# A change to a kernel

A Trainium2 kernel in raw Bass. Each change is traced through the code before it is run; then its result is given, and at the end why.

## The inputs

From the reference program:

~~~python
D_MODEL = 2048
BATCH = 1
SEQ = 256
DEPTH = 1
MIX_WIDTH = D_MODEL
POOL_WIDTH = MIX_WIDTH // 2
POOL_WINDOWS = (2, 4, 8, 16)
POOL_GROUP = POOL_WIDTH // len(POOL_WINDOWS)
ATTN_WIDTH = MIX_WIDTH - POOL_WIDTH
HEAD_DIM = 128
N_HEADS = ATTN_WIDTH // HEAD_DIM
DILATED_PATTERNS = ((128, 1), (512, 4), (2048, 16))
MAX_WINDOW = max(w for w, _ in DILATED_PATTERNS)
Q_BLOCK = 128
IN_WIDTH = POOL_WIDTH + 3 * ATTN_WIDTH
D_FF = 4 * D_MODEL
NORM_EPS = 1e-6
N_MEM = 256
D_MIX = D_MODEL
D_DELTA = D_MIX // 2
D_CONV = D_MIX - D_DELTA
DN_HEADS = 8
DN_HEAD_DIM = D_DELTA // DN_HEADS
DN_CONV_W = 4
DN_CHUNK = 64
CF_CONV_W = 31
XA_HEADS = 4
XA_HEAD_DIM = D_MODEL // XA_HEADS
D_FF_2 = 4 * D_MODEL
EPS = 1e-6
D_IN = 4 * D_DELTA + 2 * DN_HEADS + 2 * D_CONV
_drawn_inputs = setup_inputs
def setup_inputs(seed=0):
    out = dict(first_inputs(seed))
    for name, value in second_inputs(seed + 1).items():
        if name != "x":
            out[name + "_2"] = value
    return out
def setup_inputs(seed=0):
    import zlib
    import numpy as np
    out = dict(_drawn_inputs(seed))
    spreads = {}
    factors = {'norm_mix_g_2': 3.596,
     'dn_norm_g_2': 8.0,
     'cf_dw_b_2': 3.221,
     'cf_ln_g_2': 20.3,
     'cf_ln_b_2': 23.556,
     'norm_xa_g_2': 8.0,
     'norm_mem_g_2': 8.0,
     'norm_mlp_g_2': 12.62,
     'norm_final_g_2': 22.649}
    for name, (base, spread) in spreads.items():
        noise = np.random.default_rng([zlib.crc32(name.encode()), seed]).standard_normal(out[name].shape)
        drawn = base * np.exp(spread * noise) if base else spread * noise
        out[name] = __import__('jax').numpy.asarray(drawn.astype(out[name].dtype))
    for name, factor in factors.items():
        out[name] = (out[name] * factor).astype(out[name].dtype)
    return out
~~~

## The kernel

This version passes the check below. Parts that the changes do not touch are left out, as marked.

~~~python
from contextlib import ExitStack
import numpy as np
import concourse.bass as bass
from concourse import mybir
F32 = mybir.dt.float32
F32R = mybir.dt.float32r
ACT = mybir.ActivationFunctionType
ALU = mybir.AluOpType
AX_X = mybir.AxisListType.X
P = 128
T = 256
TT = T // P
D = 2048
KT = D // P
FF = 4 * D
HALF = FF // 2
HK = HALF // P
EPS = 1e-6
COLS = 1024
BANK = 512
STEP = 2
# ... lines 22 to 24 left out
SIDE = 32
HEADS = 8
HD = 128
CHUNK = 64
# ... lines 29 to 33 left out
XHEADS = 4
XHD = D // XHEADS
XDT = XHD // P
# ... lines 37 to 42 left out
    same = (i[:, None] // CHUNK) == (i[None, :] // CHUNK)
# ... lines 44 to 72 left out
        self.eng, self.sem, self.n = eng, sem, 0
# ... lines 74 to 78 left out
def build(nc, x, mem, vectors, squares, alibi, pool_avg, w_in, pool_w, pool_scale, w_out, w_up, w_down,
          final_g, w_in2, a_log, dt_bias, w_out2, wq, wk, wv, wo, w1, w2, final_g2, out):
    ctx = ExitStack()
    with ctx:
        def sem(name):
            return ctx.enter_context(nc.semaphore(name))
# ... lines 85 to 87 left out
        def at(name, shape, where, dtype=F32):
            return nc.alloc_sbuf_tensor_at(name, shape, dtype, offset=base + int(where * KB))
        X = at("residual", [P, TT, D], 0)
        HHI = at("stationary_hi", [P, KT, T], 16, F32R)
        HLO = at("stationary_lo", [P, KT, T], 32, F32R)
# ... lines 93 to 151 left out
        rden = small("rden", [P, 2, 2])
# ... lines 153 to 175 left out
        XT = units_at("inverse_t", 3)
# ... lines 177 to 180 left out
        KBG = at("k_beta_decayed", [P, TT, HEADS, HD], slot(0))
        U = at("u", [P, TT, HEADS, HD], slot(5))
        WT = at("w_t", [P, HEADS, T], slot(7))
# ... lines 184 to 220 left out
        KV = at("kv", [P, 4, TT, COLS], slot(1))
        V_0, K_0, K_1, V_1 = (KV[:, n] for n in range(4))
        KXT = at("kx_t", [P, KT, T], slot(8))
        QX = at("qx", [P, TT, D], slot(5))
        QXT = at("qx_t", [P, KT, T], slot(2))
        PX = at("probs", [P, 2, TT, T], slot(7))
        PXT = at("xprobs_t", [P, 2, TT, T], slot(7) + 4)
        ps = ctx.enter_context(nc.psum_tensor("ps", [P, 8, BANK], F32))
# ... lines 229 to 264 left out
        ht_hi = sem("ht_hi")
        ht_lo = sem("ht_lo")
# ... lines 267 to 346 left out
        c_sq_summed = sem("c_sq_summed")
        c_var = sem("c_var")
        c_rstd = sem("c_rstd")
# ... lines 350 to 355 stand in the diff
        ws_done = sem("ws_done")
        vn_ready = sem("vn_ready")
        qs_ready = sem("qs_ready")
# ... lines 359 to 369 left out
        kx_ready = sem("kx_ready")
        xscored = sem("xscored")
        xmax = sem("xmax")
# ... lines 373 to 380 stand in the diff
        S_MLP, P_MLP = S_OUT + 2 * PS, P_OUT + 2
        HALF_STEPS = 4 * PS + 2 * (HK // STEP)
        HALF_PASSES = 6
# ... lines 384 to 396 left out
        (H_IN, H_OUT, H_MLP, H_IN2, H_MEM, H_OUT2, H_XQ, H_XO, H_MLP2) = range(9)
# ... lines 398 to 429 left out
        def wait_used(eng, name):
# ... lines 431 to 444 left out
            else:
                h, half = name
                eng.wait_ge(ht_hi, KT * h + KT // 2 * (half + 1))
                eng.wait_ge(ht_lo, KT * h + KT // 2 * (half + 1))
# ... lines 449 to 472 left out
            tokens = [i for i in ALL if i not in BY_POOL.get(name, ())]
            move(eng, name, tokens, hidden_landed, moved(name)[0] - 64 * len(tokens))
        def move_by_pool(eng, name):
# ... lines 476 to 482 stand in the diff
        def gain(k):
            return VEC[:, k // P, k % P:k % P + 1]
        def rstd_of(n, t):
# ... lines 486 to 500 left out
        def _(sp):
# ... lines 502 to 507 left out
            def load_pass(s0, w, c0, first=0, behind=None, move=None):
                for k in range(PS):
                    load(s0 + k, blocks(w)[(first + k) % PS, :, :, c0:c0 + COLS])
                    if k == behind:
                        move()
            def load_x(n, first, end):
                cols = slice(first * P, end * P)
                sp.dma_start(X[:, :, cols], x.rearrange("(t p) d -> p t d", p=P)[:, :, cols]).then_inc(x_landed[n], 16)
            def load_mlp(m, s0, p_m, h, up, down):
                rows = down.rearrange("(h s j p) n -> h s p j n", h=2, j=STEP, p=P)
                for half in range(2):
                    h0, p0, q0 = s0 + half * HALF_STEPS, p_m + half * HALF_PASSES, 8 * m + 4 * half
                    for p in range(4):
                        c0 = half * HALF + p * COLS
                        for k in range(PS):
                            load(h0 + p * PS + k, blocks(up)[k, :, :, c0:c0 + COLS])
# ... lines 524 to 527 left out
                    for d in range(2):
                        for k in range(HK // STEP):
                            load(h0 + 4 * PS + d * (HK // STEP) + k, rows[half, k, :, :, d * COLS:(d + 1) * COLS])
# ... lines 531 to 586 left out
        def _(pool):
# ... lines 588 to 596 left out
            def root(n, width, power=None, times=None):
                cols = slice(TT * n, TT * n + TT)
# ... lines 599 to 648 left out
            move_by_pool(pool, "mm0")
            move_by_pool(pool, "mm1")
            move_by_pool(pool, "gl")
# ... lines 652 to 658 stand in the diff
                pool.tensor_tensor(SD[:], ST[:], egl[:, n, :].unsqueeze(2).broadcast_to([P, HEADS, HD]), ALU.mult).then_inc(sd_ready, 1)
            pool.wait_ge(osq_ready, 1)
            own.mark(pool.tensor_scalar(osum[:], osum[:], 1.0 / HD, EPS, ALU.mult, ALU.add))
# ... lines 662 to 681 left out
            for t in range(TT):
                col = slice(TT * N_F2 + t, TT * N_F2 + t + 1)
# ... lines 684 to 693 left out
        def _(pe):
# ... lines 695 to 702 left out
            def turn8(src, half, group):
                turn_tiles(src, KT // 2 * half, KT // 2 * (half + 1), group)
# ... lines 705 to 711 left out
            def stationary(h, k=KT):
                pe.wait_ge(ht_hi, KT * h + k)
                pe.wait_ge(ht_lo, KT * h + k)
# ... lines 715 to 741 left out
            def as_it_comes(s, t):
                for j in range(STEP):
                    k = STEP * s + j
                    xh = HHI[:, k, t * P:(t + 1) * P]
                    xl = HLO[:, k, t * P:(t + 1) * P]
                    if t == 0:
                        pe.wait_ge(ht_hi, k + 1)
# ... lines 749 to 754 left out
                    if t == 0:
                        pe.wait_ge(ht_lo, k + 1)
# ... lines 757 to 795 left out
            def mlp(m, s_m, p_m, h):
                pe.wait_ge(ht_lo, KT * h + KT // 2)
# ... lines 798 to 822 left out
            def during_wq_in(k, j):
# ... lines 824 to 826 left out
                elif (k, j) == (6, 0):
                    pe.wait_ge(ht_lo, KT * H_IN + KT)
# ... lines 829 to 831 left out
                elif (k, j) == (2, 0):
                    pe.wait_ge(x_landed[0], 32)
                    pe.wait_ge(ht_lo, KT * H_IN + KT // 2)
# ... lines 835 to 912 left out
            pe.wait_ge(ht_lo, KT * H_OUT + KT // 2)
# ... lines 914 to 928 left out
            def during_q(k, j):
                if (k, j) == (PS - 2, 0):
                    stationary(H_IN2)
                    pe.wait_ge(ba_split, 2)
                    for f in range(KT):
                        if f:
                            pe.matmul(ps[0:NBA, 4, 0:T], BAW[:, f, 0:NBA], HLO[:, f, :], start=False, stop=False)
                        last = pe.matmul(ps[0:2 * NBA, 4, 0:T], BAW[:, f, :], HHI[:, f, :], start=f == 0, stop=f == KT - 1)
                        if f == 0:
                            pe.matmul(ps[0:NBA, 4, 0:T], BAW[:, f, 0:NBA], HLO[:, f, :], start=False, stop=False)
# ... lines 939 to 944 left out
            def during_k(k, j):
                if (k, j) == (5, 0):
# ... lines 947 to 952 left out
                    for n in range(T // CHUNK):
                        r = CHUNK * (n % 2)
                        last = pe.matmul(ps[:, n % 2, 32 + n // 2 * HEADS:32 + (n // 2 + 1) * HEADS], ONES[r:r + CHUNK, :],
                                         gate[r:r + CHUNK, n // 2, :], start=True, stop=True)
# ... lines 957 to 966 left out
            def during_ga(k, j):
# ... lines 968 to 986 left out
                elif k == 6:
                    pe.wait_ge(qk2_ready, 3)
                    for n in range(U16):
                        for r in (0, CHUNK):
                            u = (n + r // CHUNK * HEADS) % U16
                            t, h = u // HEADS, u % HEADS
                            tokens = slice(t * P + r, t * P + r + CHUNK)
                            last = pe.matmul(ps[r:r + CHUNK, 4 + u // 4, (u % 4) * P:(u % 4 + 1) * P],
# ... lines 995 to 1010 left out
            def during_wk0(k, j):
                if j:
                    return
                if k == 4:
                    pe.wait_ge(v_ready, 1)
                    for u in range(U16):
                        t, h = u // HEADS, u % HEADS
                        last = pe.matmul(ps[:, 4 + u // 4, (u % 4) * P:(u % 4 + 1) * P], XT[:, u, :], VTOK[:, t, h * HD:(h + 1) * HD], start=True, stop=True)
                    last.then_inc(uw_done, 1)
                elif k == 5:
                    pe.wait_ge(uw_ready, 1)
# ... lines 1022 to 1030 stand in the diff
                n = k // 2
                t, r = n // 2, CHUNK * (n % 2)
                rows = slice(r, r + CHUNK)
                if k == 0:
                    return
                if k % 2 == 0:
# ... lines 1037 to 1040 left out
                    other = slice(CHUNK - r, P - r)
                    for h in range(HEADS):
                        tokens = slice(t * P + r, t * P + r + CHUNK)
                        pe.matmul(ps[rows, 4 + h // 4, (h % 4) * P:(h % 4 + 1) * P], WT[:, h, tokens], ST[:, h, :], start=True, stop=True)
                        last = pe.matmul(ps[other, 6 + h // 4, (h % 4) * P:(h % 4 + 1) * P], QT2[:, h, tokens], ST[:, h, :], start=True, stop=True)
                    last.then_inc(ws_done, 1)
                else:
                    pe.wait_ge(kdec_ready, 1)
                    if n == 0:
                        pe.wait_ge(uw_ready, 2)
# ... lines 1051 to 1053 left out
                    if n + 1 < T // CHUNK:
                        for h in range(HEADS):
                            last = pe.matmul(ps[:, 4 + h // 4, (h % 4) * P:(h % 4 + 1) * P], KTOK[rows, t, h * HD:(h + 1) * HD], U[rows, t, h, :], start=True, stop=True)
# ... lines 1057 to 1061 left out
            def during_wv1(k, j):
                if (k, j) == (6, 0):
                    left(P_KV + 2)
                    pe.wait_ge(o_final, TT)
                    turn8(lambda k, t: O[:, t, k, :], 0, 1)
# ... lines 1067 to 1083 left out
            pe.wait_ge(ht_lo, KT * H_IN2 + KT // 2)
# ... lines 1085 to 1103 left out
            pe.wait_ge(ht_lo, KT * H_OUT2 + KT // 2)
            gemm_pass(S_OUT2, P_OUT2, during_out0, H_OUT2)
            gemm_pass(S_OUT2 + PS, P_OUT2 + 1)
            pe.wait_ge(ht_lo, KT * H_XQ + KT // 2)
            gemm_pass(S_Q, P_Q, None, H_XQ)
            def xscores(h, b0):
                for q in range(TT):
                    for d in range(XDT):
                        last = pe.matmul(ps[:, b0 + h % 2, q * T:(q + 1) * T], QXT[:, XDT * h + d, q * P:(q + 1) * P],
# ... lines 1113 to 1133 stand in the diff
                    left(P_Q)
                    turn_rows(lambda c, t: QX[:, t, c * P:(c + 1) * P], 1, kx_turned)
                elif k == 3:
# ... lines 1137 to 1145 left out
            def during_wo0(k, j):
                if (k, j) == (0, 1):
                    left(P_Q + 1)
                    turn_rows(lambda c, t: QX[:, t, COLS + c * P:COLS + (c + 1) * P], 0, kx_turned)
# ... lines 1150 to 1153 left out
                elif (k, j) == (2, 0):
                    xturn(2, 0)
                    xturn(3, 0)
# ... lines 1157 to 1162 stand in the diff
            gemm_pass(S_O + PS, P_O + 1)
            mlp(1, S_MLP2, P_MLP2, H_MLP2)
            last_two_steps(S_END - 2)
        @block.scalar
        def _(act):
            own = Own(act, act_own)
            def split_next(s):
# ... lines 1170 to 1175 left out
                act.activation(WHI[:, s % NSPLIT], RAW[:, s % NRAW], ACT.Copy).then_inc(hi_ready, 1)
# ... lines 1177 to 1179 left out
            def split_turned(h, g, half, group):
                split_tiles(h, g, KT // 2 * half, KT // 2 * (half + 1), group)
            def split_tiles(h, g, first, end, group):
                for k in range(first, end):
                    act.wait_ge(turned, TURNED[h] + k // 2 + 1)
                    v = ps[:, 4 * group + (k % 8) // 2, (k % 2) * T:(k % 2 + 1) * T]
                    if g is None:
                        act.activation(HHI[:, k, :], v, ACT.Copy).then_inc(ht_hi, 1)
                    else:
                        act.activation(HHI[:, k, :], v, ACT.Copy, scale=gain(g(k))).then_inc(ht_hi, 1)
            def split_blocks(h, g0, half):
                wait_landed(act, (h, half))
                for m in range(KT // 2):
                    k = KT // 2 * half + m
                    act.activation(HHI[:, k, :].rearrange("p (j r) -> p j r", r=SIDE),
                                   blocks_of((h, half))[1][:, :, :, m, :].rearrange("p t i r -> p (t i) r"), ACT.Copy, scale=gain(g0 + k)).then_inc(ht_hi, 1)
            def left(s_end, p, t, dst, func=ACT.Copy, norm=None):
# ... lines 1197 to 1209 left out
            def mlp(m, s_m, p_m, norm, h, g_of):
                for half in range(2):
                    s0, p0, q0 = s_m + half * HALF_STEPS, p_m + half * HALF_PASSES, 8 * m + 4 * half
                    def hidden_hi(p):
                        act.wait_ge(hidden_squared, q0 + p + 1)
                        for t in range(TT):
                            act.activation(AHI[:, 8 * p:8 * p + 8, t * P:(t + 1) * P].rearrange("p m (i r) -> p m i r", r=SIDE),
                                           RS[:, t].rearrange("p i m r -> p m i r"), ACT.Copy).then_inc(at_hi, 1)
# ... lines 1218 to 1239 left out
            def turned_probs(h):
# ... lines 1241 to 1244 left out
                act.activation(PT1[:, s, :], ps[:, 2 + s, 0:NS], ACT.Copy).then_inc(pt_ready, 1)
            act.dma_start(X[:, :, 0:T], x.rearrange("(t p) d -> p t d", p=P)[:, :, 0:T]).then_inc(x_landed[0], 16)
            act.wait_ge(halves_ready, 1)
            act.activation(table_warm[:], halves[:, 0:1], ACT.Copy)
            act.wait_ge(vec_ready, 1)
            split_tiles(H_IN, lambda k: G_IN + k, 0, STEP, 1)
            act.wait_ge(first_landed, 16)
            act.activation(WHI[:, 0, 0], RAW[:, 0, 0], ACT.Copy).then_inc(first_hi, 1)
            act.wait_ge(raw_landed[0], 16)
            act.activation(WHI[:, 0, 1], RAW[:, 0, 1], ACT.Copy).then_inc(hi_ready, 1)
            split_tiles(H_IN, lambda k: G_IN + k, STEP, 2 * STEP, 1)
            for n in range(4):
                for k in range(PS):
# ... lines 1258 to 1268 left out
                    elif n in (1, 2) and k == 5:
                        wait_landed(act, ("aq", "ak")[n - 1])
                        act.activation((QT, KTT)[n - 1][:].rearrange("p h (j r) -> p h j r", r=SIDE),
                                       RS_U[:].rearrange("p t i m r -> p m (t i) r"), ACT.Copy).then_inc((qt_ready, kt_ready)[n - 1], 1)
# ... lines 1273 to 1287 left out
            for n in range(2):
                for k in range(PS):
                    if n > 0 or k >= AHEAD:
                        split_next(S_OUT + n * PS + k)
                    if (n, k) == (0, 2):
                        act.wait_ge(pooled, 1)
                        act.activation(DT[:].rearrange("p h t -> p (h t)"), ps[:, 4:8, :].rearrange("p b n -> p (b n)"), ACT.Copy).then_inc(pooled_ready, 1)
# ... lines 1295 to 1306 left out
            act.activation(BAW[:, :, 0:NBA], BARAW[:], ACT.Copy).then_inc(ba_split, 1)
            flat_low = ps[:, 0:4, :].rearrange("p b n -> p (b n)")
            flat_high = ps[:, 4:8, :].rearrange("p b n -> p (b n)")
            def conv_load(n):
# ... lines 1311 to 1314 left out
                act.activation(CIN[:, :, CONV - 1:].rearrange("p c (j r) -> p c j r", r=SIDE), RS[:].rearrange("p t i m r -> p m (t i) r"), ACT.Copy).then_inc(cin_ready, 1)
# ... lines 1316 to 1318 left out
            def back_store(n, dst):
                wait_landed(act, ("bq", None, "bv")[n])
                act.activation(dst[:, 0, :].rearrange("p (h i c) -> p h i c", h=HEADS, c=SIDE),
                               (RS_BQ, None, RS_BV)[n][:, :, 0].rearrange("p i h c -> p h i c"), ACT.Copy).then_inc(sec0, 1)
            def conv_store(dst, group):
                act.wait_ge(conv_back, 1)
                act.activation(dst[:, 0, :], ps[:, 4 * group:4 * group + 2, :].rearrange("p b n -> p (b n)"), ACT.Copy).then_inc(sec0, 1)
# ... lines 1326 to 1341 left out
            for k in range(PS):
# ... lines 1343 to 1354 left out
                elif k == 5:
                    act.wait_ge(gate_summed, 1)
                    act.activation(egl[:].rearrange("p (t b) h -> p b t h", b=2), ps[:, 0:2, 32:48].rearrange("p b (t h) -> p b t h", h=HEADS), ACT.Exp)
                    act.activation(gcs[:].rearrange("p t h -> p (t h)"), ps[:, 0, 0:U16], ACT.Copy).then_inc(gcs_ready, 1)
# ... lines 1359 to 1365 left out
            for k in range(PS):
# ... lines 1367 to 1371 left out
                elif k in (4, 5):
                    if k == 4:
                        act.wait_ge(rows_ready, 1)
                        act.activation(GROWS[0:U16, :], ps[0:U16, 4, 0:P], ACT.Copy).then_inc(diag_ready, 1)
# ... lines 1376 to 1394 left out
            for k in range(PS):
# ... lines 1396 to 1399 left out
                if k in (2, 3, 4):
                    act.wait_ge(qk2_turned, k - 1)
                    dst = (QT2, KT2[:], KBT)[k - 2]
                    act.activation(dst.rearrange("p h t -> p (h t)"), flat_high, ACT.Copy).then_inc(qk2_ready, 1)
# ... lines 1404 to 1408 left out
            def split_memory(n):
                for k in MEMORY_TILES[n]:
# ... lines 1411 to 1413 left out
                    act.activation(HHI[:, k, :].rearrange("p (j r) -> p j r", r=SIDE), RS_M[2 * k // KT][:, :, :, k % (KT // 2), :].rearrange("p t i r -> p (t i) r"),
                                   ACT.Copy, scale=gain(G_MEM + k)).then_inc(ht_hi, 1)
            for k in range(PS):
# ... lines 1417 to 1419 left out
                elif k == LEVELS:
                    act.wait_ge(w_done, k - 1)
                    act.wait_ge(xw_done, k - 2)
                    act.activation(WL[:], of_level(4), ACT.Copy).then_inc(inv_a, 1)
                    act.wait_ge(inv_done, 1)
                    act.wait_ge(inv_b, 1)
                    for r in (0, CHUNK):
                        rows, cols = slice(r, r + SIDE), slice(r + SIDE, r + CHUNK)
                        last = act.activation(XT[rows, 0:PAIRS, cols], of_level(6)[rows],
                                              ACT.Copy, scale=-1.0)
                    last.then_inc(inv_a, 1)
                split_memory(k)
            for k in range(PS):
# ... lines 1433 to 1438 left out
                elif k == 2:
                    wait_landed(act, "gl")
                    act.wait_ge(pad31_ready, 1)
                    act.activation(CIN31[:, :, DW - 1:].rearrange("p c (j r) -> p c j r", r=SIDE), RS_U[:].rearrange("p t i m r -> p m (t i) r"), ACT.Copy).then_inc(c31_in, 1)
                elif k == 3:
                    act.wait_ge(c31_in, 1)
                    act.wait_ge(bke_ready, 1)
                    for t in range(TT):
                        for h in range(HEADS):
                            last = act.activation(KBG[:, t, h, :], KTOK[:, t, h * HD:(h + 1) * HD], ACT.Copy, scale=bke[:, t, h:h + 1])
                    last.then_inc(kbg_ready, 1)
                elif k == 4:
# ... lines 1451 to 1458 stand in the diff
                    for t in range(TT):
                        for h in range(HEADS):
                            v = KTOK[:, t, h * HD:(h + 1) * HD]
                            last = act.activation(v, v, ACT.Copy, scale=kd[:, t, h:h + 1])
                    last.then_inc(kdec_ready, 1)
            for k in range(PS):
# ... lines 1465 to 1468 left out
                if k == 1:
                    act.wait_ge(state_done, 1)
                    act.activation(ST[:], ps[:, 4:6, :].rearrange("p b (h d) -> p (b h) d", d=HD), ACT.Copy).then_inc(state_ready, 1)
                elif k == 3:
                    act.wait_ge(attn_done, 1)
                    act.activation(O[0:CHUNK, 0], ps[0:CHUNK, 6:8, :].rearrange("p b (h d) -> p (b h) d", d=HD), ACT.Copy).then_inc(qs_ready, 1)
                elif k % 2 == 0 and k:
                    n = k // 2
                    t, rows = n // 2, slice(CHUNK * (n % 2), CHUNK * (n % 2) + CHUNK)
                    other = slice(CHUNK - rows.start, P - rows.start)
                    act.wait_ge(ws_done, n)
                    act.activation(O[rows, t], ps[other, 6:8, :].rearrange("p b (h d) -> p (b h) d", d=HD), ACT.Copy).then_inc(qs_ready, 1)
            for k in range(PS):
# ... lines 1482 to 1494 left out
                if k in (5, 6):
                    t = k - 5
                    for h in range(HEADS):
                        u = t * HEADS + h
                        last = act.activation(O[:, t, h, :], O[:, t, h, :], ACT.Copy, scale=orst[:, u:u + 1])
                    last.then_inc(o_final, 1)
            for k in range(PS):
                split_next(S_KV + 3 * PS + k)
                if k == 0:
                    for t in range(TT):
                        left(S_KV + 3 * PS, P_KV + 2, t, V_0[:, t, :])
                elif k == 6:
                    split_turned(H_OUT2, lambda k: G_DN, 0, 1)
            for k in range(PS):
                split_next(S_OUT2 + k)
                if k == 0:
                    left(S_OUT2, P_KV + 3, 0, V_1[:, 0, :])
# ... lines 1512 to 1515 left out
                elif k in (3, 4):
                    act.wait_ge(c_final, k - 2)
                    for c in range(4 * k - 12, 4 * k - 8):
                        act.activation(CS[:, c, :], COUT31[:, c, :], ACT.Silu, scale=dw_vec(1, c), bias=dw_vec(2, c)).then_inc(cs_ready, 1)
                        act.wait_ge(cs_ready, c + 1)
                        act.activation(HHI[:, HEADS + c, :], CS[:, c, :], ACT.Copy).then_inc(ht_hi, 1)
            for k in range(PS):
                split_next(S_OUT2 + PS + k)
                if k in (1, 3):
                    n = (k - 1) // 2
                    wait_landed(act, ("xk0", "xk1")[n])
                    act.activation(KXT[:, 8 * n:8 * n + 8, :].rearrange("p h (j r) -> p h j r", r=SIDE),
                                   (RS_XQ, RS_U)[n][:].rearrange("p t i m r -> p m (t i) r"), ACT.Copy).then_inc(kx_ready, 1)
                elif k == 6:
                    split_blocks(H_XQ, G_XQ, 0)
            def xprobs_of(h, b0):
                s = h % 2
                act.wait_ge(xmax, h + 1)
                if h >= 2:
                    act.wait_ge(xturned, h - 1)
                for q in range(TT):
# ... lines 1537 to 1552 stand in the diff
                    split_next(S_Q + n * PS + k)
                    if (n, k) == (0, 1):
                        act.wait_ge(out1, P_OUT2 + 2)
# ... lines 1556 to 1558 left out
                    elif (n, k) == (1, 0):
                        left(S_Q + PS, P_Q, 0, QX[:, 0, 0:COLS], norm=N_XQ)
                    elif (n, k) == (1, 2):
                        act.wait_ge(kx_turned, 1)
                        act.activation(QXT[:, 0:8, :].rearrange("p k t -> p (k t)"), flat_high, ACT.Copy).then_inc(kx_ready, 1)
                    elif (n, k) == (1, 4):
                        xprobs_of(0, 4)
                        xprobs_of(1, 4)
# ... lines 1567 to 1577 stand in the diff
                for k in range(PS):
                    if n > 0 or k >= AHEAD:
                        split_next(S_O + n * PS + k)
                    if (n, k) == (0, 1):
                        xprobs_of(2, 0)
                        xprobs_of(3, 0)
                    elif (n, k) == (0, 2):
# ... lines 1585 to 1592 stand in the diff
            mlp(1, S_MLP2, P_MLP2, N_MLP2, H_MLP2, G_MLP2)
            def square_last(t, c):
                act.wait_ge(last_added, 2 * t + c + 1)
                act.activation(ps[:, 2 * t + c, :], X[:, t, COLS + c * BANK:COLS + (c + 1) * BANK], ACT.Square,
                               accum_out=ss_last[:, t, c:c + 1]).then_inc(last_sq, 1)
            def scale_early(t, c):
# ... lines 1599 to 1601 left out
                act.activation(v, v, ACT.Copy, scale=rstd_of(N_F2, t)).then_inc(early_final, 1)
# ... lines 1603 to 1613 left out
        def _(dve):
            own = Own(dve, dve_own)
            def split_next(s):
# ... lines 1617 to 1620 left out
                dve.tensor_tensor(WLO[:, s % NRAW], RAW[:, s % NRAW], WHI[:, s % NSPLIT].bitcast(F32), ALU.subtract).then_inc(lo_ready, 1)
            def split_turned(h, g, half, group):
                split_tiles(h, g, KT // 2 * half, KT // 2 * (half + 1), group)
            def split_tiles(h, g, first, end, group):
                for k in range(first, end):
                    dve.wait_ge(ht_hi, KT * h + k // 2 * 2 + 2)
                    v = ps[:, 4 * group + (k % 8) // 2, (k % 2) * T:(k % 2 + 1) * T]
                    if g is None:
                        dve.tensor_tensor(HLO[:, k, :], v, HHI[:, k, :].bitcast(F32), ALU.subtract).then_inc(ht_lo, 1)
                    else:
                        dve.scalar_tensor_tensor(HLO[:, k, :], v, gain(g(k)), HHI[:, k, :].bitcast(F32), ALU.mult, ALU.subtract).then_inc(ht_lo, 1)
            def turn(name, rows, p):
                if name in RT_AFTER:
                    wait_landed(dve, RT_AFTER[name])
                for t, o in enumerate((out0, out1)):
                    dve.wait_ge(o, p + 1)
                    dve.transpose(blocks_of(name)[0][:, t, :].rearrange("p (g m r) -> p g m r", g=P // SIDE, r=SIDE),
                                  rows[:, t, :].rearrange("p (m g r) -> p g m r", g=P // SIDE, r=SIDE)).then_inc(blocks_turned, 1)
# ... lines 1639 to 1647 left out
            def split_blocks(h, g0, half):
                for m in range(KT // 2):
                    k = KT // 2 * half + m
                    dve.wait_ge(ht_hi, KT * h + k // 2 * 2 + 2)
                    dve.scalar_tensor_tensor(HLO[:, k, :].rearrange("p (j r) -> p j r", r=SIDE),
                                             blocks_of((h, half))[1][:, :, :, m, :].rearrange("p t i r -> p (t i) r"), gain(g0 + k),
                                             HHI[:, k, :].bitcast(F32).rearrange("p (j r) -> p j r", r=SIDE),
                                             ALU.mult, ALU.subtract).then_inc(ht_lo, 1)
# ... lines 1656 to 1663 left out
            def add_residual(s_end, p, c0):
                for t, o in enumerate((out0, out1)):
# ... lines 1666 to 1670 left out
                    v = X[:, t, c0:c0 + COLS]
# ... lines 1672 to 1675 left out
            def add_scaled(s_end, p, c0, norm):
                dve.wait_ge(rstd_ready, norm + 1)
                for t, o in enumerate((out0, out1)):
# ... lines 1679 to 1683 left out
                    v = X[:, t, c0:c0 + COLS]
# ... lines 1685 to 1688 left out
            def mlp(m, s_m, p_m, norm, h, g_of):
                for half in range(2):
# ... lines 1691 to 1706 left out
                    def hidden_lo(p):
                        for t in range(TT):
                            dve.wait_ge(at_hi, TT * (q0 + p) + t + 1)
                            tiles = slice(8 * p, 8 * p + 8), slice(t * P, (t + 1) * P)
                            dve.tensor_tensor(ALO[:, tiles[0], tiles[1]].rearrange("p m (i r) -> p m i r", r=SIDE),
                                              RS[:, t].rearrange("p i m r -> p m i r"),
                                              AHI[:, tiles[0], tiles[1]].bitcast(F32).rearrange("p m (i r) -> p m i r", r=SIDE), ALU.subtract).then_inc(at_lo, 1)
# ... lines 1714 to 1776 left out
            dve.tensor_tensor(WLO[:, 0, 0], RAW[:, 0, 0], WHI[:, 0, 0].bitcast(F32), ALU.subtract).then_inc(first_lo, 1)
            dve.wait_ge(hi_ready, 1)
            dve.tensor_tensor(WLO[:, 0, 1], RAW[:, 0, 1], WHI[:, 0, 1].bitcast(F32), ALU.subtract).then_inc(lo_ready, 1)
# ... lines 1780 to 1834 left out
            dve.tensor_tensor(BAW[:, :, NBA:], BARAW[:], BAW[:, :, 0:NBA].bitcast(F32), ALU.subtract).then_inc(ba_split, 1)
# ... lines 1836 to 1938 left out
            for k in range(PS):
# ... lines 1940 to 1950 left out
                elif 3 <= k < 3 + CONV:
                    if k == 6:
                        dve.wait_ge(gcs_ready, 1)
                        dve.tensor_tensor(kd[:].rearrange("p t h -> p (t h)"), ps[:, 0, 16:16 + U16], gcs[:].rearrange("p t h -> p (t h)"), ALU.subtract).then_inc(kd_sub, 1)
# ... lines 1955 to 1986 left out
            for k in range(PS):
# ... lines 1988 to 2008 left out
                elif k in (6, 7):
# ... lines 2010 to 2013 left out
                    dve.tensor_tensor(dst[:].rearrange("p u (b c) -> p u b c", c=CHUNK), grams.unsqueeze(2).broadcast_to([P, U16, 2, CHUNK]),
                                      DEC[:].rearrange("p u (b c) -> p u b c", c=CHUNK), ALU.mult).then_inc(gram_ready, 1)
                    if k == 7:
# ... lines 2017 to 2021 left out
                        for g in range(P // SIDE):
                            rows = slice(g * SIDE, (g + 1) * SIDE)
# ... lines 2024 to 2028 left out
            def split_memory(n):
                for k in MEMORY_TILES[n]:
                    dve.wait_ge(ht_hi, KT * H_MEM + k // 2 * 2 + 2)
                    dve.wait_ge(w_used, S_IN2 + 5 * PS + k // STEP + 1)
                    dve.scalar_tensor_tensor(HLO[:, k, :].rearrange("p (j r) -> p j r", r=SIDE),
                                             RS_M[2 * k // KT][:, :, :, k % (KT // 2), :].rearrange("p t i r -> p (t i) r"), gain(G_MEM + k),
                                             HHI[:, k, :].bitcast(F32).rearrange("p (j r) -> p j r", r=SIDE), ALU.mult, ALU.subtract).then_inc(ht_lo, 1)
            for k in range(PS):
# ... lines 2037 to 2043 left out
                elif k <= LEVELS:
# ... lines 2045 to 2051 left out
                    else:
                        dve.wait_ge(xn_ready, k - 1)
                        at_diagonal(XT[:, 0:PAIRS, :], XPT).then_inc(inv_b, 1)
# ... lines 2055 to 2066 left out
                elif k == LEVELS:
                    dve.wait_ge(inv_done, 1)
                    own.wait()
                    for r in (0, CHUNK):
                        rows, cols = slice(r, r + SIDE), slice(r + SIDE, r + CHUNK)
# ... lines 2072 to 2095 left out
            for k in range(PS):
                split_next(S_KV + PS + k)
                n = k // 2
                t, r = n // 2, CHUNK * (n % 2)
                rows = slice(r, r + CHUNK)
                if k == 0:
                    dve.wait_ge(uw_ready, 1)
                elif k % 2 == 0:
                    dve.wait_ge(ws_done, n)
                    dve.tensor_tensor(U[rows, t], U[rows, t], two(4)[rows], ALU.subtract).then_inc(vn_ready, 1)
                else:
                    if 1 <= n < T // CHUNK - 1:
# ... lines 2108 to 2110 left out
                    if r:
                        seen = slice(CHUNK if t == 0 else 0, P)
# ... lines 2113 to 2125 left out
            for k in range(PS):
                split_next(S_KV + 3 * PS + k)
                if k == 6:
                    split_turned(H_OUT2, lambda k: G_DN, 0, 1)
                conv31_step(3 * PS + k)
            for k in range(PS):
                split_next(S_OUT2 + k)
                if k in (5, 6):
                    if k == 6:
                        dve.wait_ge(ht_hi, KT * (H_OUT2 + 1))
                        dve.wait_ge(ht_lo, KT * (H_OUT2 + 1))
                    turn(("xk0", "xk1")[k - 5], (K_0, K_1)[k - 5], P_KV + k - 5)
                elif k == 0:
                    left(S_OUT2, P_KV + 3, V_1[:, 1, :])
# ... lines 2140 to 2157 left out
                elif k in (3, 4):
                    for c in range(4 * k - 12, 4 * k - 8):
                        dve.wait_ge(ht_hi, KT * H_OUT2 + HEADS + c + 1)
                        dve.tensor_tensor(HLO[:, HEADS + c, :], CS[:, c, :], HHI[:, HEADS + c, :].bitcast(F32), ALU.subtract).then_inc(ht_lo, 1)
# ... lines 2162 to 2171 left out
            def xmaxima(h, b0):
                s = h % 2
                dve.wait_ge(xscored, h + 1)
                if h >= 2:
                    dve.wait_ge(xprobs, h - 1)
# ... lines 2177 to 2196 stand in the diff
                        split_next(S_Q + n * PS + k)
                    if (n, k) == (0, 1):
                        turn_residual(H_XQ, 1)
                    elif (n, k) == (0, 3):
                        split_blocks(H_XQ, G_XQ, 1)
                    elif (n, k) == (1, 0):
                        left(S_Q + PS, P_Q, QX[:, 1, 0:COLS], N_XQ)
# ... lines 2204 to 2215 stand in the diff
                    if n > 0 or k >= AHEAD:
                        split_next(S_O + n * PS + k)
# ... lines 2218 to 2228 stand in the diff
                        turn_residual(H_MLP2, 0)
                    elif (n, k) == (1, 6):
                        split_blocks(H_MLP2, G_MLP2, 0)
# ... lines 2232 to 2237 left out
            def gain_last(t, c):
                dve.wait_ge(last_added, 2 * t + c + 1)
                cols = slice(COLS + c * BANK, COLS + (c + 1) * BANK)
# ... lines 2241 to 2256 left out
def kernel(**inputs):
# ... lines 2258 to 2262 left out
    def rows(*names):
# ... lines 2264 to 2267 left out
    vectors = _np.stack([
        rows("norm_mix_g", "attn_out_norm_g", "pool_out_norm_g", "norm_mlp_g", "norm_mix_g_2", "norm_xa_g_2", "norm_mem_g_2",
             "norm_mlp_g_2", "norm_final_g"),
        rows("dn_conv_w_2", "cf_dw_b_2", "cf_ln_g_2", "cf_ln_b_2", "dn_norm_g_2"),
# ... lines 2272 to 2291 left out
~~~

## The check

Each version is built for the chip and then run in the instruction-level simulator with its race detector on. The run must end, and the outputs must be finite and agree with the reference within bounds. A version can fail by a data race, a semaphore race, a deadlock, NaN or inf, wrong values, a read of memory that it has not written, or a refusal by the build. The simulator fills memory that was never written with NaN and refuses most reads of bytes that still belong to an earlier tile.

## Change 1, to the kernel above

~~~diff
--- before.py
+++ after.py
@@ -350,6 +350,7 @@
         c_diag = sem("c_diag")
         c_spread = sem("c_spread")
         uw_done = sem("uw_done")
+        w_rows = sem("w_rows")
         uw_ready = sem("uw_ready")
         state_ready = sem("state_ready")
         sd_ready = sem("sd_ready")
@@ -373,8 +374,8 @@
         xprobs = sem("xprobs")
         xturned = sem("xturned")
         xpt = sem("xpt")
-        xnormed = sem("xnormed")
         xatt = sem("xatt")
+        xout = sem("xout")
         PS = D // (STEP * P)
         S_IN, P_IN = 0, 0
         S_OUT, P_OUT = S_IN + 4 * PS, P_IN + 4
@@ -476,7 +477,7 @@
             tokens = BY_POOL[name]
             move(eng, name, tokens, second_landed, moved(name)[1] - 64 * len(tokens))
         MEMORY_TILES = [range(0)] * 3 + [range(4), range(4, 6), range(6, 8), range(8, 10), range(10, 12), range(12, 14), range(14, 16)]
-        TURNED = {H_IN: 0, H_OUT: 8, H_OUT2: 16}
+        TURNED = {H_IN: 0, H_OUT: 8, H_OUT2: 16, H_XO: 20}
         (N_IN, N_ATT, N_POOL, N_MLP, N_F1, N_IN2, N_MEM, N_XQ, N_MLP2, N_F2) = range(NORMS)
         G_IN, G_OUT, G_MLP, G_IN2, G_XQ, G_MEM, G_MLP2, G_F1 = 0, 16, 32, 48, 64, 80, 96, 112
         G_DN = P + CONV * QK_TILES + 3 * HEADS
@@ -652,7 +653,7 @@
             pool.wait_ge(ht_hi, KT * (H_MEM + 1))
             pool.wait_ge(ht_lo, KT * (H_MEM + 1))
             pool.memset(CIN31[:, :, 0:DW - 1], 0.0).then_inc(pad31_ready, 1)
-            pool.wait_ge(uw_done, 2)
+            pool.wait_ge(w_rows, 2)
             pool.wait_ge(exps_ready, 1)
             for n in range(1, T // CHUNK - 1):
                 pool.wait_ge(state_ready, n)
@@ -1022,9 +1023,13 @@
                     pe.wait_ge(kbg_ready, 1)
                     for h in range(HEADS):
                         for t in range(TT):
-                            last = pe.matmul(ps[:, 4 + h // 2, (h % 2) * T + t * P:(h % 2) * T + (t + 1) * P],
-                                             KBG[:, t, h, :], XT[:, t * HEADS + h, :], start=True, stop=True)
-                    last.then_inc(uw_done, 1)
+                            for r in range(TT):
+                                rows = slice(r * CHUNK, (r + 1) * CHUNK)
+                                c0 = (h % 4) * P + t * CHUNK
+                                last = pe.matmul(ps[:, 4 + 2 * r + h // 4, c0:c0 + CHUNK], KBG[rows, t, h, :],
+                                                 XT[rows, t * HEADS + h, rows], start=True, stop=True)
+                                if h == HEADS - 1 and t == TT - 1:
+                                    last.then_inc(w_rows, 1)
             def during_wk1(k, j):
                 if j:
                     return
@@ -1113,21 +1118,22 @@
                                          KXT[:, XDT * h + d, :], start=d == 0, stop=d == XDT - 1)
                 last.then_inc(xscored, 1)
             def xturn(h, b0):
-                pe.wait_ge(xnormed, h + 1)
+                pe.wait_ge(xprobs, h + 1)
                 for k in range(TT):
                     for q in range(TT):
                         last = pe.transpose(ps[:, b0 + 2 + h % 2, k * T + q * P:k * T + (q + 1) * P], PX[:, h % 2, q, k * P:(k + 1) * P], IDENT)
                 last.then_inc(xturned, 1)
             def xattend(h, b0):
                 pe.wait_ge(xpt, h + 1)
-                for d in range(XDT):
-                    c0 = (h % 2) * XHD + d * P
+                for q in range(TT):
                     for k in range(TT):
-                        last = pe.matmul(ps[:, b0 + 2 * (h % 2) + d // 2, (d % 2) * T:(d % 2 + 1) * T],
-                                         (V_0, V_1)[h // 2][:, k, c0:c0 + P], PXT[:, h % 2, k, :], start=k == 0, stop=k == TT - 1)
-                    if d % 2:
-                        last.then_inc(xatt, 1)
+                        last = pe.matmul(ps[:, b0 + 2 * (h % 2) + q, :], PXT[:, h % 2, k, q * P:(q + 1) * P],
+                                         (V_0, V_1)[h // 2][:, k, (h % 2) * XHD:(h % 2 + 1) * XHD], start=k == 0, stop=k == TT - 1)
+                last.then_inc(xatt, 1)
             def during_wq1(k, j):
+                if (k, j) == (7, 1):
+                    pe.wait_ge(xout, 2)
+                    turn8(lambda k, t: QX[:, t, k * P:(k + 1) * P], 0, 1)
                 if j:
                     return
                 if k == 2:
@@ -1157,6 +1163,9 @@
                 elif (k, j) == (3, 0):
                     xattend(2, 0)
                     xattend(3, 0)
+                elif (k, j) == (3, 1):
+                    pe.wait_ge(xout, XHEADS)
+                    turn8(lambda k, t: QX[:, t, k * P:(k + 1) * P], 1, 0)
             gemm_pass(S_Q + PS, P_Q + 1, during_wq1)
             pe.wait_ge(ht_lo, KT * H_XO + KT // 2)
             gemm_pass(S_O, P_O, during_wo0, H_XO)
@@ -1451,8 +1460,9 @@
                     act.wait_ge(uw_done, 1)
                     act.activation(U[:].rearrange("p t h d -> p (t h d)"), flat_high, ACT.Copy).then_inc(uw_ready, 1)
                 elif k == 5:
-                    act.wait_ge(uw_done, 2)
-                    act.activation(WT[:].rearrange("p h t -> p (h t)"), flat_high, ACT.Copy).then_inc(uw_ready, 1)
+                    act.wait_ge(w_rows, 2)
+                    act.activation(WT[:].rearrange("p h (t r c) -> p r (h t) c", t=TT, c=CHUNK),
+                                   flat_high.rearrange("p (r u c) -> p r u c", r=TT, c=CHUNK), ACT.Copy).then_inc(uw_ready, 1)
                 elif k == 6:
                     act.wait_ge(kbg_ready, 1)
                     act.wait_ge(exps_ready, 1)
@@ -1537,16 +1547,11 @@
                     last = act.activation(PX[:, s, q, :], ps[:, b0 + s, q * T:(q + 1) * T], ACT.Exp, bias=nmax[:, s, q:q + 1],
                                           scale=float(XHD) ** -0.5, accum_out=den[:, h, q:q + 1])
                 last.then_inc(xprobs, 1)
-            def split_attended(h, b0):
-                for n in range(2):
-                    act.wait_ge(xatt, 2 * h + n + 1)
-                    k = XDT * h + 2 * n
-                    act.activation(HHI[:, k:k + 2, :].rearrange("p k t -> p (k t)"), ps[:, b0 + 2 * (h % 2) + n, :], ACT.Copy).then_inc(ht_hi, 2)
             def xturned_probs(h, b0):
                 s = h % 2
                 act.wait_ge(xturned, h + 1)
                 if h >= 2:
-                    act.wait_ge(xatt, 2 * (h - 1))
+                    act.wait_ge(xatt, h - 1)
                 act.activation(PXT[:, s].rearrange("p k t -> p (k t)"), ps[:, b0 + 2 + s, :], ACT.Copy).then_inc(xpt, 1)
             for n in range(2):
                 for k in range(PS):
@@ -1567,11 +1572,9 @@
                     elif (n, k) == (1, 5):
                         xturned_probs(0, 4)
                         xturned_probs(1, 4)
-                    elif (n, k) == (1, 6):
-                        split_attended(0, 4)
-                        split_attended(1, 4)
             split_next(S_O)
             left(S_Q + 2 * PS, P_Q + 1, 0, QX[:, 0, COLS:2 * COLS], norm=N_XQ)
+            split_turned(H_XO, None, 0, 1)
             act.wait_ge(kx_turned, 2)
             act.activation(QXT[:, 8:16, :].rearrange("p k t -> p (k t)"), flat_low, ACT.Copy).then_inc(kx_ready, 1)
             for n in range(2):
@@ -1585,8 +1588,7 @@
                         xturned_probs(2, 0)
                         xturned_probs(3, 0)
                     elif (n, k) == (0, 3):
-                        split_attended(2, 0)
-                        split_attended(3, 0)
+                        split_turned(H_XO, None, 1, 0)
                     elif (n, k) == (1, 6):
                         split_blocks(H_MLP2, G_MLP2, 0)
             ahead(S_MLP2)
@@ -2177,20 +2179,14 @@
                 own.mark(dve.tensor_reduce(nmax[:, s, :], ps[:, b0 + s, :].rearrange("p (q k) -> p q k", q=TT), AX_X, ALU.max))
                 own.wait()
                 dve.tensor_scalar(nmax[:, s, :], nmax[:, s, :], -float(XHD) ** -0.5, None, ALU.mult).then_inc(xmax, 1)
-            def xnormalised(h):
+            def xweighted(h, b0):
                 s = h % 2
-                dve.wait_ge(xprobs, h + 1)
+                dve.wait_ge(xatt, h + 1)
                 own.mark(dve.reciprocal(rden[:, s, :], den[:, h, :]))
                 own.wait()
                 for q in range(TT):
-                    last = dve.tensor_scalar(PX[:, s, q, :], PX[:, s, q, :], rden[:, s, q:q + 1], None, ALU.mult)
-                last.then_inc(xnormed, 1)
-            def split_attended(h, b0):
-                for n in range(2):
-                    k = XDT * h + 2 * n
-                    dve.wait_ge(ht_hi, KT * H_XO + k + 2)
-                    dve.tensor_tensor(HLO[:, k:k + 2, :].rearrange("p k t -> p (k t)"), ps[:, b0 + 2 * (h % 2) + n, :],
-                                      HHI[:, k:k + 2, :].bitcast(F32).rearrange("p k t -> p (k t)"), ALU.subtract).then_inc(ht_lo, 2)
+                    last = dve.tensor_scalar(QX[:, q, h * XHD:(h + 1) * XHD], ps[:, b0 + 2 * s + q, :], rden[:, s, q:q + 1], None, ALU.mult)
+                last.then_inc(xout, 1)
             for n in range(2):
                 for k in range(PS):
                     if n > 0 or k >= AHEAD:
@@ -2204,12 +2200,11 @@
                     elif (n, k) == (1, 4):
                         xmaxima(0, 4)
                         xmaxima(1, 4)
-                        xnormalised(0)
-                        xnormalised(1)
                     elif (n, k) == (1, 6):
-                        split_attended(0, 4)
-                        split_attended(1, 4)
+                        xweighted(0, 4)
+                        xweighted(1, 4)
             split_next(S_O)
+            split_turned(H_XO, None, 0, 1)
             left(S_Q + 2 * PS, P_Q + 1, QX[:, 1, COLS:2 * COLS], N_XQ)
             for n in range(2):
                 for k in range(PS):
@@ -2218,11 +2213,10 @@
                     if (n, k) == (0, 1):
                         xmaxima(2, 0)
                         xmaxima(3, 0)
-                        xnormalised(2)
-                        xnormalised(3)
                     elif (n, k) == (0, 3):
-                        split_attended(2, 0)
-                        split_attended(3, 0)
+                        xweighted(2, 0)
+                        xweighted(3, 0)
+                        split_turned(H_XO, None, 1, 0)
                     elif (n, k) == (1, 0):
                         add_residual(S_O + PS, P_O, 0)
                     elif (n, k) == (1, 1):
~~~

### Trace

1. Hunks in order.
 - New semaphores `w_rows` and `xout`; `xnormed` removed. `TURNED` gains `H_XO: 20`.
 - GpSimd: `uw_done` 2 becomes `w_rows` 2.
 - PE W product: per-chunk K=64 matmuls into banks 4 to 7.
 - PE `xturn` waits `xprobs`; `xattend` produces token-major output with one `xatt` per head; `turn8` is added at (7,1) of the second wq pass and at (3,1) of the first wo pass.
 - ACT: WT copy rearranged; `split_attended` replaced by `split_turned(H_XO, ...)`; the PXT reuse wait becomes `h - 1`.
 - DVE: `xnormalised` and `split_attended` replaced by `xweighted` (PSUM to QX, scaled by `rden`) and `split_turned`.

2. W product, addresses. For h=0,t=0,r=0 the output is bank 4, columns 0:64; r=1 goes to bank 6, columns 0:64. For h=3,t=1 the start is 3*128+64=448, ending at 512, inside the bank. For h=7,t=1,r=1 it is bank 7, columns 448:512. The offset in `flat_high` is r*1024 + (2h+t)*64, which is exactly `"p (r u c)"` with u=2h+t. The destination `"p h (t r c) -> p r (h t) c"` has h stride 256 and t stride 128, so (h t) merges into 16 steps of 128, with r stride 64. Token t*128+r*64+c receives the right column.

3. Does dropping the off-diagonal part of XT alter W? W for chunk r needs only the in-chunk block of the inverse. The same-chunk mask and the `(0, CHUNK)` corner writes make XT block diagonal, so the dropped terms are zero.

4. Do two row tiles meet in one bank? Rows 0:64 write banks 4 and 5; rows 64:128 write 6 and 7. The Trainium skill's PSUM page warns that TensorE writes from different row tiles to one bank and quadrant collide; `4 + 2 * r + h // 4` keeps them apart. Every matmul has `start=True, stop=True`, so clearing a bank's bits harms no open sum. The earlier U data in these banks is read before `pe.wait_ge(uw_ready, 1)`.

5. `w_rows`: one increment per r at h=7,t=1, total 2. ACT and GpSimd both wait for 2, so neither can pass on one half. The TensorE page says matmuls complete in program order, so the final increment covers all. `uw_done` now stops at 1; the printed remaining wait is for 1. Any wait in unprinted lines cannot be judged. ACT at k=5 has already issued the U copy, so no new cycle arises there.

6. Removal of `xnormed`. `xturn(h)` now reads PX as ACT wrote it and waits `xprobs` h+1, incremented on the second ACT Exp, after the first on ACT's FIFO. PX slot reuse: `xprobs_of(2)` waits `xturned` 1, incremented after `xturn(0)` read slot 0. No DVE access to PX remains.

7. `xattend` banks, b0=4: head 0 writes banks 4,5, which held the scores. Could ACT still be reading head 1's scores in bank 5? `xpt` 1 comes from `xturned_probs(0, 4)` at (1,5), queued on ACT after both `xprobs_of` calls at (1,4); DVE's `xmaxima` reads precede those through `xmax`. Head 1 writes 6,7 after `xpt` 2, once both probability copies have left. Each q owns a bank, k=0 starts and k=1 accumulates, N=512 fills one bank. Operands: `PXT[:, s, k, q*P:...]` is keys by queries, V is keys by 512, giving query by feature as intended.

8. `xatt` counts. For h=2, PXT slot 0 needs head 0's product: `xatt` >= 1. For h=3, >= 2. DVE waits h+1, i.e. 1 to 4. All agree with one increment per head.

9. `xweighted`: one PSUM tensor, an SBUF `[P,1]` scalar, an SBUF output: legal on VectorE. `rden` is marked and waited before use, as a same-engine read-after-write requires. `den` from ACT reaches DVE through xprobs, xturn, xturned, xpt, xatt. Normalising after the product is algebraically the same, since each row is now a query on a partition.

10. Overwriting QX. Head 0 writes columns 0:512; the q values there were read by `turn_rows` before the scores, which precede `xatt` on PE. ACT's earlier write of t=0 is ordered through the same chain. Columns 1024:2048 are turned at wo (0,1), long before `xatt` 3. The first half's writes and the later `left` touch disjoint columns. QX's 16 KiB at `slot(5)` is followed by PX at `slot(7)`, and it now lives until wo (3,1). The printed MLP2 block work follows `add_residual(S_O + PS, P_O, 0)`, which waits for the whole P_O pass, after that turn.

11. First `turn8`, group 1, banks 4 to 7: `xout` 2 means DVE has read all four banks. The running pass must be in banks 0 to 3, as `flat_high` work during it shows. DVE's (1,6) needs `xatt` 1 and 2; the PE lines between k=3 and the function's end are unprinted, but the removed ACT and DVE code consumed the same heads at (1,6). DVE has already issued the split for step 7, at the top of (1,6). PE needs that split at step 7, and `xweighted` needs nothing from step 7, so there is no cycle.

12. `turned` count: H_IN 8, H_OUT 8, H_OUT2 only its half 0, 4; hence base 20. Tiles 0,1 wait 21; tiles 14,15 wait 28. The body of `turn_tiles` is unprinted, but the readers' `k // 2 + 1` fixes one increment per two tiles.

13. Overwriting HHI/HLO tiles 0 to 7 while the second wq pass runs? These are read at steps 0 to 3; the turn sits in step 7 of the in-order PE, so those reads are complete. ACT writes HHI, and DVE waits `ht_hi` to the end of each pair, so the two never read one bank together. PE waits `ht_lo` 16*H_XO+8 before P_O enters banks 4 to 7.

14. Order between ACT and DVE after the loop: ACT does `left` then the split; DVE does the split then its `left`. DVE waits on ACT; ACT's `left` waits on PE's t=0 half of the pass and, with `norm=N_XQ`, on `rstd_ready`, which its `left` at (1,0) already waited for. PE's wait for `ht_lo` precedes its need for DVE's `left`. Closed.

15. Second half: PE (3,0) attends heads 2,3; DVE (0,3) weights them, giving `xout` 4; PE (3,1) turns columns 8 to 15 into banks 0 to 3, free because DVE's reads are done; ACT waits `turned` 25 to 28, DVE follows on `ht_hi`. Tiles 8 to 15 serve steps 4 on; DVE's split for step 4 comes before, at the top of (0,3). The tile map k = 4h+d matches column h*512+d*128. `ht_hi` and `ht_lo` still total 16 each, so later counts hold.

16. Weighing: no race, count error or layout error appears in the printed lines. The riskiest new access is the `turn8` into banks 4 to 7 just after DVE's attended reads, closed by `pe.wait_ge(xout, 2)`; the next is row-tile sharing, closed by `4 + 2 * r`. Remaining risk lies in unprinted waits. The forecast is that the version passes.

Verdict before the run: it passes the check (chance of passing: 87 in 100).

### Result

The version passed the check. It also gave the right result on a Trainium2 chip.

## Why change 1 passed

A near version failed with a data race:

~~~text
PsumBankConflict: PSUM bank conflict (core 0): PE WRITE(ps) and the earlier PE WRITE(ps) both use PSUM bank 6, partitions 0-31, and nothing orders them: the earlier instruction is PE instruction #6155 and engine PE is only synchronized with PE instructions through #6123. PSUM collision: two Tensor Engine matmuls from different row tiles (stationary operands at SBUF partitions 64 and 0, tiling mode 64x128) write the same PSUM bank quadrant (partitions 0-127 and 0-127) without ordering. The PE array runs different row tiles of one tiling mode concurrently; on trn2 this is NRT error 1004 (PSUM_COLLISION) at 4 or more fp32 columns per matmul and silently wrong sums at 1-2 columns.
[cut]
~~~

From that version to this one (the hunks that bear on the fault; 2 others are left out):

~~~diff
--- before.py
+++ after.py
@@ -1021,12 +1022,13 @@
                     pe.wait_ge(uw_ready, 1)
                     pe.wait_ge(kbg_ready, 1)
-                    for n in range(HEADS):
+                    for h in range(HEADS):
                         for t in range(TT):
-                            for r in (0, CHUNK):
-                                h = (n + r // CHUNK * (HEADS // 2)) % HEADS
-                                c0 = (h % 2) * T + t * P + r
-                                last = pe.matmul(ps[:, 4 + h // 2, c0:c0 + CHUNK], KBG[r:r + CHUNK, t, h, :],
-                                                 XT[r:r + CHUNK, t * HEADS + h, r:r + CHUNK], start=True, stop=True)
-                    last.then_inc(uw_done, 1)
+                            for r in range(TT):
+                                rows = slice(r * CHUNK, (r + 1) * CHUNK)
+                                c0 = (h % 4) * P + t * CHUNK
+                                last = pe.matmul(ps[:, 4 + 2 * r + h // 4, c0:c0 + CHUNK], KBG[rows, t, h, :],
+                                                 XT[rows, t * HEADS + h, rows], start=True, stop=True)
+                                if h == HEADS - 1 and t == TT - 1:
+                                    last.then_inc(w_rows, 1)
             def during_wk1(k, j):
                 if j:
@@ -1459,6 +1461,7 @@
                     act.activation(U[:].rearrange("p t h d -> p (t h d)"), flat_high, ACT.Copy).then_inc(uw_ready, 1)
                 elif k == 5:
-                    act.wait_ge(uw_done, 2)
-                    act.activation(WT[:].rearrange("p h t -> p (h t)"), flat_high, ACT.Copy).then_inc(uw_ready, 1)
+                    act.wait_ge(w_rows, 2)
+                    act.activation(WT[:].rearrange("p h (t r c) -> p r (h t) c", t=TT, c=CHUNK),
+                                   flat_high.rearrange("p (r u c) -> p r u c", r=TT, c=CHUNK), ACT.Copy).then_inc(uw_ready, 1)
                 elif k == 6:
                     act.wait_ge(kbg_ready, 1)
~~~

The riskiest place is the W product. It now contracts 64 rows at a time: `KBG[rows, t, h, :]` starts at partition 0 or 64, so two row tiles of the PE array alternate with no wait between them. Each writes all 128 output partitions.

The rule comes from the message and from the Trainium skill's PSUM page: matmuls of different row tiles may not be in one bank quadrant at once, and software must order them.

The near version placed its output at bank `4 + h // 2`, with the head staggered by half. Bank 6 then holds heads 4 and 5. Rows 64 write it at n = 0 and 1, and rows 0 write it at n = 4 and 5, with no wait between. The message names bank 6 and stationary partitions 64 and 0; the pair is likely one of those. Staggering separates neighbours in issue order but does not order the later writer.

The passing line is `ps[:, 4 + 2 * r + h // 4, c0:c0 + CHUNK]`: r = 0 owns banks 4 and 5, r = 1 owns 6 and 7, so no bank is shared. Since r now selects the bank, the ACT copy must undo it. `"p (r u c) -> p r u c"` into `"p h (t r c) -> p r (h t) c"` does, with offset r*1024 + (2h + t)*64.

The trace in hindsight. The forecast was right. Step 4 decided it, by asking whether two row tiles meet in one bank and closing that with `4 + 2 * r + h // 4`. Step 2's offsets recount correctly: h=7, t=1, r=1 lands in bank 7, columns 448 to 512. 

Some steps rested on lines left out: step 3 on where the `same` mask is applied, step 10 on the wait inside `add_residual`, step 11 on the PE lines that attend heads 0 and 1, step 12 on the body of `turn_tiles`, and step 14 on the wait inside `left`. The pass shows no fault the check can see in any of them, nor in other `uw_done` waits.

To carry over. When a full matmul is split into row-tile matmuls, list for every PSUM bank which row tiles write it over the whole unsynchronised run, not just adjacent pairs, and check that the evacuating copy follows any changed bank layout.
